# A change to a kernel

A Trainium2 kernel in raw Bass. Each change is traced through the code before it is run; then its result is given, and at the end why.

## The inputs

From the reference program:

~~~python
D_MODEL = 1024
BATCH = 1
SEQ = 1024
DEPTH = 2
GRID_W = 64
CTX_LEN = 256
W_CONV = D_MODEL
W_LRU = D_MODEL
W_EVEN = W_CONV + W_LRU
N_LRU_HEADS = 8
LRU_HEAD_DIM = W_LRU // N_LRU_HEADS
CONV_WIDTH = 31
CONV_PAD = (15, 15)
SHORT_CONV_WIDTH = 4
SHORT_CONV_PAD = (2, 1)
LRU_C = 8.0
W_POOL = 2 * D_MODEL
POOL_WINDOWS = (2, 4, 8, 16)
N_POOL_GROUPS = len(POOL_WINDOWS)
POOL_GROUP_DIM = W_POOL // N_POOL_GROUPS
N_EVEN = (DEPTH + 1) // 2
N_ODD = DEPTH // 2
RMS_EPS = 1e-6
LN_EPS = 1e-5
PLE_DIM = 256
N_MIXERS = 2
EPS = 1e-6
GLA_HEADS = 4
GLA_KEY_DIM = D_MODEL // 2
GLA_VAL_DIM = D_MODEL
GLA_DK = GLA_KEY_DIM // GLA_HEADS
GLA_DV = GLA_VAL_DIM // GLA_HEADS
GLA_GATE_RANK = 16
GLA_GATE_NORMALIZER = 16.0
GLA_CHUNK = 64
GLA_IN = 2 * GLA_KEY_DIM + 2 * GLA_VAL_DIM + GLA_GATE_RANK
FOX_HEADS = 16
FOX_WIDTH = D_MODEL
FOX_HD = FOX_WIDTH // FOX_HEADS
FOX_BLOCK = 128
FOX_IN = 4 * FOX_WIDTH + FOX_HEADS
N_GLA = (DEPTH + 1) // 2
N_FOX = DEPTH // 2
def setup_inputs(seed=0):
    out = dict(first_inputs(seed))
    for name, value in second_inputs(seed + 1).items():
        if name != "x":
            out[name + "_2"] = value
    return out
def setup_inputs(seed=0):
    import zlib
    import numpy as np
    out = dict(_drawn_inputs(seed))
    spreads = {}
    factors = {'ev_conv_b': 8.0,
     'ev_ln_g': 5.155,
     'ev_ln_b': 8.0,
     'ev_b_r': 8.0,
     'ev_b_i': 8.0,
     'od_scale': 2.907,
     'norm_mixer_2': 2.912,
     'gla_o_norm_2': 5.949,
     'fox_q_norm_2': 8.0,
     'fox_k_norm_2': 8.0,
     'ple_norm_2': 8.0,
     'final_norm_2': 2.715}
    for name, (base, spread) in spreads.items():
        noise = np.random.default_rng([zlib.crc32(name.encode()), seed]).standard_normal(out[name].shape)
        drawn = base * np.exp(spread * noise) if base else spread * noise
        out[name] = __import__('jax').numpy.asarray(drawn.astype(out[name].dtype))
    for name, factor in factors.items():
        out[name] = (out[name] * factor).astype(out[name].dtype)
    return out
~~~

## The kernel

This version passes the check below. Parts that the changes do not touch are left out, as marked.

~~~python
import numpy as np
import concourse.bass as bass
from concourse import mybir
F32, F32R, BF16 = mybir.dt.float32, mybir.dt.float32r, mybir.dt.bfloat16
ALU, ACT, AX = mybir.AluOpType, mybir.ActivationFunctionType, mybir.AxisListType
P = 128
D = 1024
T = 1024
C = 256
KT = D // P
TC = T + C
HALF = 512
TAPS, PAD = 31, 15
# ... lines 14 to 18 left out
KB = 1024
STREAMS = [
    ("w_even_in", 4, [1024, 1024, 1024, 512, 1024, 1024] * 2),
    ("w_even_out", 4, [1024] * 4),
# ... lines 23 to 27 left out
    ("w_gla_in", 4, [1024] * 6),
    ("w_gla_out", 4, [1024] * 2),
    ("w_ple_0", 8, [640, 640]),
    ("w_fox_gate", 1, [1024]),
    ("w_fox_in", 8, [1024] * 4),
# ... lines 33 to 38 stand in the diff
VEC = {}
_at = 0
for _name, _n in [("c", 16), ("mod_b", 48), ("norm_g", 16), ("conv_w", 8 * TAPS), ("conv_b", 8),
                  ("ln_g", 8), ("ln_b", 8), ("sconv_w", 32), ("sconv_b", 8), ("b_r", 16), ("b_i", 16),
                  ("lam", 16), ("od_scale", 16), ("final_g", 8), ("norm_mixer", 16), ("b_a", 4),
                  ("o_norm", 2), ("q_norm", 1), ("k_norm", 1), ("b_f", 1), ("ple_norm", 16),
                  ("final_norm", 8), ("rcount", 4 * ROW), ("ident", P), ("ones", P), ("heads", P)]:
# ... lines 46 to 48 left out
class Line:
# ... lines 50 to 55 left out
    def go(self, ins):
        ins.then_inc(self.sem, 1)
        self.k += 1
    def sync(self, back=0):
        self.eng.wait_ge(self.sem, self.base + (self.k - back))
    def repeat(self, times, steps, body):
        start = self.base + self.k
        with self.eng.Fori(0, times) as i:
            self.base, self.k = start + i * steps, 0
            body(i)
            assert self.k == steps, (self.k, steps)
        self.base, self.k = start + times * steps, 0
def build(nc, dram, out):
    base = (nc.sbuf_base + 31) // 32 * 32
    R0, R1, MISC = base + 32 * KB - 160, base + 96 * KB - 160, base + 160 * KB - 160
    assert MISC + 48 * KB <= nc.sbuf_usable_end, (MISC, nc.sbuf_usable_end)
    def sb(name, cols, at, dt=F32):
        return nc.alloc_sbuf_tensor_at("t_" + name, [P, cols], dt, offset=at)
    sems = {}
    def S(name):
        if name not in sems:
            sems[name] = nc.alloc_semaphore(name)
        return sems[name]
# ... lines 79 to 93 left out
    nsp8 = sb("nsp8", 16, sm + 640)
# ... lines 95 to 107 left out
    h_hi, h_lo = sb("h_hi", 8192, R0, F32R), sb("h_lo", 8192, R0 + 32 * KB, F32R)
    y_hi, y_lo = sb("y_hi", 8192, R1, F32R), sb("y_lo", 8192, R1 + 32 * KB, F32R)
    xr = sb("xr", 8192, MISC)
    xs_ = sb("rs", 1024, MISC + 32 * KB)
# ... lines 112 to 131 left out
    def V(name, j=0, n=1):
        return vec[:, bass.ds(VEC[name][0] + j, n)]
    ident, ones, heads = V("ident", 0, P), V("ones", 0, P), V("heads", 0, P)
    ps = nc.alloc_psum_tensor("ps", [P, 8, HALF], F32)
    def slot(s, cols=1024):
        return ps[:, 2 * s:2 * s + 2, :].rearrange("p a b -> p (a b)")[:, 0:cols]
# ... lines 138 to 140 left out
    def bank(b, lo=0, hi=HALF):
        return ps[:, b, lo:hi]
    def scratch(name, n, cols=1024):
        return nc.dram_tensor(name, [n * P, cols], F32, kind="Internal").ap()
    yb_hi_d, yb_lo_d, ga_d = scratch("yb_hi_d", 9), scratch("yb_lo_d", 9), scratch("ga_d", 8)
    x_d = scratch("x_d", 8)
    negc_d = nc.dram_tensor("negc_d", [16, 1024], F32, kind="Internal").ap()
    def tile(ap, m):
        return ap[bass.ds(m * P, P), :]
    def col(t, m, n=1024):
        return t[:, bass.ds(m * n, n)]
    first, n = {}, 0
    for name, times, widths in STREAMS:
        first[name] = n
        n += passes(name) * times * len(widths)
        assert len(widths) % 2 == 0 or times == 1
    TILES = n
    def wbuf(name, j):
        return (first[name] + j) % 2
    PHASES = ["start", "even_in", "even_out", "odd_a", "oout_a", "odd_b", "oout_b",
              "gla", "gout", "ple0", "fox", "fout", "ple1", "end"]
    def begin(eng, phase):
        k = PHASES.index(phase)
        if k:
            eng.wait_ge(S("phase_ended"), 3 * k)
    def end(eng):
# ... lines 167 to 187 stand in the diff
    pa, pb = sb("pa", 8 * 80, MISC + 40 * KB + 2560), sb("pb", 8 * 80, MISC + 40 * KB + 5120)
    qin, kin, kdec, cum, te = (sb(nm, T, MISC + 4 * i * KB) for i, nm in enumerate(["qin", "kin", "kdec", "cum", "te"]))
    vt = sb("vt", 2048, MISC + 20 * KB)
    kdt = sb("kdt", T, MISC + 28 * KB)
    att = sb("att", T, MISC + 32 * KB)
    st = sb("st", 2048, MISC + 36 * KB)
    cmask = sb("cmask", T, MISC + 44 * KB)
    alr = sb("alr", T, R1 + 60 * KB)
    osq = sb("osq", 2048, MISC)
    pair_buf = []
    for par in range(2):
        at = MISC + 16 * KB * par
        b = {nm_: sb(f"{nm_}{par}", T, at + 4 * KB * n, F32R) for n, nm_ in enumerate(["qh", "ql", "kh", "kl"])}
        b |= {nm_ + "_f": sb(f"{nm_}_f{par}", T, at + 4 * KB * n) for n, nm_ in enumerate(["qh", "ql", "kh", "kl"])}
# ... lines 202 to 221 left out
    MU = [(t, lo, min(lo + 4, t + 1)) for t in range(8) for lo in range(0, t + 1, 4)]
# ... lines 223 to 263 left out
    def _(sp):
# ... lines 265 to 275 left out
        def at_least(sem, v):
            if not isinstance(v, int) or v > 0:
                sp.wait_ge(S(sem), v)
                sp.sem_inc(S("sp_waited"), 1)
# ... lines 280 to 297 left out
        def load_tile(name, i, j, at, w, widths, before=0):
            sp.wait_ge(S("w_split"), first[name] + before + j + i * len(widths) + 1)
            if name == "w_fox_in":
                sp.sem_inc(S("sp_waited"), 1)
            b = wbuf(name, j)
            sp.dma_start(wst[b][:, 0:w],
                         dram[name][bass.ds(i * P, P), at:at + w]).then_inc(S(f"w_loaded{b}"), 16)
# ... lines 305 to 317 left out
        for name, times, widths in STREAMS:
            if name == "w_fox_in":
                fox_pair(0, widths)
                fox_pair(1, widths)
                with sp.Fori(0, times - 2) as i:
                    fox_pair(i + 2, widths)
                for c in range(2):
                    store_max(times - 1, c)
                    load_max(times - 1, c)
                continue
# ... lines 328 to 334 stand in the diff
        pool.sem_inc(S("w_split"), 2)
        pool.memset(tri[:, :], 0.0).then_inc(S("tri"), 1)
        pool.memset(idb[:, :], 0.0).then_inc(S("tri"), 1)
        pool.wait_ge(S("tri"), 2)
        pool.affine_select(out=tri[:, :], in_=tri[:, :], compare_op=ALU.is_ge, fill=-1e30, base=0,
# ... lines 340 to 342 left out
        def split_tile(name, i, j, w, widths, before):
            n = first[name] + before + j + i * len(widths)
            b = wbuf(name, j)
            if name == "w_gla_in" and j == 4:
                pool.wait_ge(S("g_att"), i + 1)
                for q in range(2):
                    pool.sem_inc(S("pool_begun"), 1)
# ... lines 350 to 356 left out
            pool.wait_ge(S("w_used"), n + 1)
            pool.sem_inc(S("pool_begun"), 1)
            pool.tensor_copy(wh[b][:, 0:w], wst[b][:, 0:w]).then_inc(S("w_high"), 1)
            pool.wait_ge(S("w_high"), n + 1)
            for q in range(4):
                c = slice(q * w // 4, (q + 1) * w // 4)
                pool.tensor_tensor(wl[b][:, c], wst[b][:, c], wh[b][:, c].bitcast(F32),
                                   ALU.subtract).then_inc(S("w_low"), 1)
            pool.wait_ge(S("w_low"), 4 * (n + 1))
            pool.sem_inc(S("w_split"), 1)
        for name, times, widths in STREAMS:
# ... lines 368 to 372 left out
    def _(pe):
# ... lines 374 to 383 left out
        def project(s, dst, hi, lo, kts=8, off=0, kt0=0, ready=None, chunks=None, start=True, stop=True,
                    ks=None):
            for k in ks or range(kts):
                w1, w2 = wtile(s, kts, off)[k]
                if ready:
                    ready(k)
                for c0, cn, o in chunks or [(0, HALF, dst[:, 0:HALF]), (HALF, HALF, dst[:, HALF:2 * HALF])]:
                    src = o[1:] if isinstance(o, tuple) else (hi, lo)
                    o = o[0] if isinstance(o, tuple) else o
                    stride = T if src[0] is not hc_hi else C
                    x1 = src[0][:, (kt0 + k) * stride + c0:(kt0 + k) * stride + c0 + cn]
                    x2 = src[1][:, (kt0 + k) * stride + c0:(kt0 + k) * stride + c0 + cn]
                    pe.matmul(o, w1, x1, start=start and k == 0, stop=False)
                    pe.matmul(o, w1, x2, start=False, stop=False)
                    last = pe.matmul(o, w2, x1, start=False, stop=stop and k == kts - 1)
            return last
        def take(name, i, j):
            per = len(next(w for nm, _, w in STREAMS if nm == name))
            pe.wait_ge(S("w_split"), first[name] + j + 3 + i * per)
# ... lines 403 to 410 left out
        def half_ready(name, c):
            return lambda k: pe.wait_ge(S("h_ready"), h_base(name, c) + k + 1)
        def half_stats(name, c):
# ... lines 414 to 416 left out
            if name == "oout_b":
                pe.matmul(bank(4 + c), ones, th(2), start=True, stop=True).then_inc(S("scaled_stats"), 1)
# ... lines 419 to 421 left out
        def out_by_halves(name, nm, ready, operand):
            base = first[nm]
            for c in range(2):
                for m in range(8):
# ... lines 426 to 432 left out
                    if t == 8:
                        project(wbuf(nm, t), None, *operand, chunks=pieces_, ready=r, ks=range(4))
                        half_stats(name, 0)
                        project(wbuf(nm, t), None, *operand, chunks=pieces_, ready=r, ks=range(4, 8))\
                            .then_inc(S("w_used"), 1)
                    else:
                        project(wbuf(nm, t), None, *operand, chunks=pieces_, ready=r).then_inc(S("w_used"), 1)
        def finish(name, after):
            pe.wait_ge(S("w_used"), first[after] + 2)
            end(pe)
            half_stats(name, 1)
        def two_tiles(name, after, tiles, evacuated):
            for c in range(2):
                evacuated(c)
                for k in range(KT):
                    for b, dst in tiles:
                        last = project(b, None, h_hi, h_lo, ks=(k,), chunks=[(c * HALF, HALF, bank(dst + c))],
                                       ready=half_ready(name, c) if b == tiles[0][0] else None)
                        if c == 1 and k == KT - 1:
                            last.then_inc(S("w_used"), 1)
                    if c == 0 and k == 1:
                        finish(name, after)
        pe.sem_inc(S("w_used"), 2)
        pe.wait_ge(S("silc"), 1)
        for c in range(NCHUNK + 1):
            if c == 3:
                stats(0, sq0)
                pe.wait_ge(S("cx_sq"), 1)
                pe.matmul(bank(5, 0, C), ones, cx_rs[:, :], start=True, stop=True).then_inc(S("cx_stats"), 1)
# ... lines 462 to 475 left out
                                        mrow[(c - 1) % 2][0:2, q * P:(q + 1) * P], ident[0:2, 0:2])
                last.then_inc(S("mod_turned"), 1)
        pe.wait_ge(S("mod_turned"), NCHUNK)
        end(pe)
        def even_head(i, q):
# ... lines 481 to 505 stand in the diff
                    pe.matmul(o, w1, u_hi[:, c0:c0 + cn], start=True, stop=False)
                    pe.matmul(o, w1, u_lo[:, c0:c0 + cn], start=False, stop=False)
                    last = pe.matmul(o, w2, u_hi[:, c0:c0 + cn], start=False, stop=True)
                if g < 3:
# ... lines 510 to 529 stand in the diff
        end(pe)
        begin(pe, "even_out")
        def out_pair(nm, i, parts, ring, tiles):
            j = 0
            for p_, (hi, lo, ready) in enumerate(parts):
                for q in range(2):
                    if p_ == 0:
                        pe.wait_ge(S(ring), 8 * out_pair.call[nm] + 2 * i + q + 1)
                    take(nm, i, j)
                    project(j % 2, slot(q), hi, lo, ready=ready if q == 0 else None, start=(p_ == 0),
                            stop=(p_ == len(parts) - 1)).then_inc(S("w_used"), 1)
                    j += 1
        out_pair.call = {"w_even_out": 0, "w_odd_out_a": 1, "w_odd_out_b": 2, "w_gla_out": 3, "w_fox_out": 4}
        for k in range(KT):
            pe.wait_ge(S("ln_sq"), k + 1)
            for b in range(2):
# ... lines 546 to 553 stand in the diff
        end(pe)
        def odd_groups(part):
            nm = "w_odd_in_" + "ab"[part]
            def group(i, chase=False):
                g = 2 * part + i
                act = lambda n: pe.wait_ge(S("o_act"), 8 * g + n)
                yev = lambda n: pe.wait_ge(S("o_y"), 4 * g + n)
                if chase:
# ... lines 562 to 564 left out
                    for k in range(KT):
                        for j in range(2):
                            last = project(j, slot(j), h_hi, h_lo, ks=(k,), ready=hready(1))
                            if k == KT - 1:
                                last.then_inc(S("w_used"), 1)
                for j in range(2 if chase else 0, 4):
                    (act, yev)[j % 2](7 + j // 2 if j % 2 == 0 else 3 + j // 2)
                    take(nm, i, j)
                    project(j % 2, slot(j), h_hi, h_lo).then_inc(S("w_used"), 1)
                for j in range(4):
# ... lines 575 to 577 left out
                    project(0, slot(a), h_hi, h_lo).then_inc(S("w_used"), 1)
# ... lines 579 to 582 left out
                    project(1, slot(b), d_hi, d_lo, kts=4).then_inc(S("w_used"), 1)
# ... lines 584 to 589 left out
            pe.wait_ge(S("w_used"), first["w_odd_out_" + "ab"[part]] + 2)
            end(pe)
        def out_phase(nm, ready, stat, after, operand=(y_hi, y_lo)):
            with pe.Fori(0, 4) as i:
                out_pair(nm, i, [(*operand, ready)], "x_added", 2)
            pe.wait_ge(S("w_used"), first[after] + 2)
# ... lines 596 to 633 left out
        def gla_head(i, begun=False):
# ... lines 635 to 663 left out
            for r in range(4):
                if r >= 2:
                    pe.wait_ge(S("g_st"), 16 * i + 4 * (r - 1) + 1)
                for c in range(4):
                    n = 4 * r + c
                    lo = 64 * (n % 2)
# ... lines 670 to 702 left out
        gla_head(0, begun=True)
# ... lines 704 to 709 left out
        def ple(r, before):
# ... lines 711 to 714 left out
            for c in range(2):
                for m in range(8):
# ... lines 717 to 734 left out
                    project(wbuf(nm, 1), None, h_hi, h_lo, kts=5, kt0=3, ready=lambda k: hr(k + 3), start=False,
                            chunks=piece).then_inc(S("w_used"), 1)
# ... lines 737 to 878 left out
    def _(act):
        line = Line(act, S("act_line"))
        A = act.activation
# ... lines 882 to 895 left out
        def squares_of(name, t, skip=()):
# ... lines 897 to 903 left out
            A(sq_half(t), xh(*divmod(t, 8)), ACT.Square).then_inc(S("half_sq"), 1)
        def half_rs2(c):
            act.wait_ge(S("rs2_in"), c + 1)
            line(A(th(3), th(3), ACT.Ln, bias=eps6[:, 0:1], scale=1.0 / D))
            A(th(3), th(3), ACT.Exp, scale=-0.5).then_inc(S("rs2"), 1)
        def half_high(name, c, k):
            n = h_base(name, c) + k
            act.wait_ge(S("n_scaled"), n + 1)
            A(hcol(h_hi, c, k), th(4 + k % 2), ACT.Copy).then_inc(S("n_high"), 1)
# ... lines 913 to 921 left out
        def high(r):
            act.wait_ge(S("stats"), r["stat"] + 1)
            rsqrt(xs_[:, :], slot(3), D, eps6).then_inc(S("rs"), 1)
            if r.get("op") is None:
                return
            for k in range(KT):
# ... lines 928 to 933 left out
                else:
                    A(col(h_hi, k), t[:, :], ACT.Copy).then_inc(S("n_high"), 1)
        act.wait_ge(S("vec_loaded"), 16)
        act.wait_ge(S("consts"), 1)
        A(silc[:, :], V("c", 0, 16), ACT.Silu).then_inc(S("silc"), 1)
        def mod_row(c):
# ... lines 940 to 942 left out
            A(mrow[c % 2][0:2, :], bank(2 + c % 2)[0:2, :], ACT.Copy).then_inc(S("mod_row"), 1)
        mod_row(0)
        mod_row(1)
        for k in range(KT):
# ... lines 947 to 949 left out
            A(squares[:, (k % 2) * T:(k % 2 + 1) * T], col(xr, k), ACT.Square).then_inc(S("x_sq"), 1)
        act.wait_ge(S("ctx_loaded"), 16)
        for k in range(KT):
            A(squares[:, (2 + k) * T:(2 + k) * T + C], ctxr[:, k * C:(k + 1) * C], ACT.Square).then_inc(S("c_sq"), 1)
        line(A(lt[0][:, :], V("lam", 0, 16), ACT.Abs))
        A(lt[0][:, :], lt[0][:, :], ACT.Exp, scale=-1.0).then_inc(S("lam_exp"), 1)
        act.wait_ge(S("stats"), 1)
        rsqrt(sq0[:, :], slot(3), D, eps6).then_inc(S("rs"), 1)
        act.wait_ge(S("cx_stats"), 1)
        rsqrt(cx_rs[:, :], bank(5, 0, C), D, eps6).then_inc(S("cx_rs"), 1)
        for c in range(2, 6):
            mod_row(c)
        for k in range(KT):
            act.wait_ge(S("n_scaled"), k + 1)
            A(col(h_hi, k), n_tmp[k % 3][:, :], ACT.Identity, bias=modv[:, 2 * k:2 * k + 1]).then_inc(S("n_high"), 1)
            if k in (2, 5, 7):
                mod_row(6 + (2, 5, 7).index(k))
        for c in range(9, NCHUNK):
            mod_row(c)
        act.wait_ge(S("c_scaled"), 1)
        A(hc_hi[:, :], ctxr[:, :], ACT.Copy).then_inc(S("c_high"), 1)
        act.wait_ge(S("c_high"), 1)
# ... lines 972 to 1042 stand in the diff
                act.wait_ge(S("ln_var"), k - 1)
            A(tmp[k % 2][:, :], col(uc, k), ACT.Square).then_inc(S("ln_sq"), 1)
        act.wait_ge(S("ln_var"), 8)
# ... lines 1046 to 1051 stand in the diff
                A(col(uc, k), col(uc, k), ACT.Silu, bias=V("ln_b", k), scale=V("ln_g", k)).then_inc(S("ln_silu"), 1)
            if 1 <= k <= KT:
                act.wait_ge(S("ya_gated"), k)
                A(col(y_hi, k - 1), col(uc, k - 1), ACT.Copy).then_inc(S("ya_high"), 1)
                if k + 1 < KT:
                    act.dma_start(tmp[(k - 1) % 2][:, :], tile(ga_d, k + 1)).then_inc(S(f"ga_loaded{(k - 1) % 2}"), 16)
            if k >= 2:
                act.wait_ge(S("ya_ready"), k - 1)
                act.dma_start(col(xr, k - 2), tile(dram["xT"], k - 2)).then_inc(S("x_in"), 16)
        def stored(m):
            act.wait_ge(S("x_new"), m + 1)
            act.dma_start(tile(x_d, m), col(xr, m)).then_inc(S("x_stored"), 16)
        with act.Fori(0, KT) as m:
            stored(m)
        act.sem_inc(S("o_act"), 8)
# ... lines 1067 to 1070 left out
        def odd_groups(part):
            nm = "w_odd_in_" + "ab"[part]
            def group(i):
                g = 2 * part + i
                w0 = first[nm] + 2
                ev = lambda ins: ins.then_inc(S("o_act"), 1)
                for j in range(4):
                    act.wait_ge(S("w_used"), w0 + j + 1 + i * 12)
# ... lines 1079 to 1084 left out
                    act.sem_inc(S("o_act"), 1)
                for j in range(4):
                    act.wait_ge(S("w_used"), w0 + 5 + 2 * j + i * 12)
# ... lines 1088 to 1093 left out
        def out_load(src):
            for k in range(KT):
                act.dma_start(col(xr, k), tile(src, k)).then_inc(S("x_in"), 16)
        begin(act, "odd_a")
        odd_groups(0)
        def out_phase(r, name, store=True):
            begin(act, name)
            out_load(x_d)
            if store:
                def stored(m):
                    act.wait_ge(S("x_new"), 8 * r + m + 1)
                    act.dma_start(tile(x_d, m), col(xr, m)).then_inc(S("x_stored"), 16)
# ... lines 1106 to 1139 left out
        def gla_head(i):
            wu = lambda n: act.wait_ge(S("w_used"), first["w_gla_in"] + 2 + n + 6 * i)
# ... lines 1142 to 1347 left out
    def _(dve):
        line = Line(dve, S("dve_line"))
        TT_, TS, STT = dve.tensor_tensor, dve.tensor_scalar, dve.scalar_tensor_tensor
# ... lines 1351 to 1356 left out
        for k in range(KT):
# ... lines 1358 to 1364 left out
            dve.sem_inc(S("x_sq_used"), 1)
        dve.sem_inc(S("sq_ready"), 1)
# ... lines 1367 to 1370 left out
        dve.sem_inc(S("cx_sq"), 1)
# ... lines 1372 to 1382 left out
        line(STT(out=lt[2][:, :], in0=lt[2][:, :], scalar=2.0, in1=lt[1][:, :], op0=ALU.mult, op1=ALU.add))
# ... lines 1384 to 1396 left out
        def normalize(stat, op, gain=None, layer=None, bufs=tmp, rs=xs_):
            dve.wait_ge(S("rs"), stat + 1)
            for k in range(KT + 2):
                if k < KT:
                    t = bufs[k % 3]
                    if k >= 3:
                        dve.wait_ge(S("h_ready"), 8 * op + k - 2)
# ... lines 1404 to 1406 left out
                if k >= 1 and k <= KT:
                    dve.wait_ge(S("n_high"), 8 * op + k)
                    t, hi, lo = bufs[(k - 1) % 3][:, :], col(h_hi, k - 1).bitcast(F32), col(h_lo, k - 1)
                    if layer is None:
                        ins = TT_(lo, t, hi, ALU.subtract)
                    else:
                        ins = STT(out=lo, in0=t, scalar=mod(layer, 0, 0, k - 1), in1=hi, op0=ALU.add, op1=ALU.subtract)
                    ins.then_inc(S("h_ready"), 1)
            dve.wait_ge(S("h_ready"), 8 * op + 8)
        normalize(0, 0, layer=0, bufs=n_tmp, rs=sq0)
        dve.wait_ge(S("cx_rs"), 1)
        c3 = ctxr[:, :].rearrange("p (k c) -> p k c", c=C)
        line(TT_(c3, c3, cx_rs[:, :].rearrange("p (o c) -> p o c", o=1).to_broadcast((P, KT, C)), ALU.mult))
        for k in range(KT):
            c = ctxr[:, k * C:(k + 1) * C]
            line.go(TS(c, c, gsc[:, 8 + k:9 + k], mod(0, 1, 0, k), ALU.mult, ALU.add))
        line.sync()
        dve.sem_inc(S("c_scaled"), 1)
        mod_layer(1)
        dve.wait_ge(S("c_high"), 1)
        line(TT_(hc_lo[:, :], ctxr[:, :], hc_hi[:, :].bitcast(F32), ALU.subtract))
        end(dve)
# ... lines 1429 to 1502 stand in the diff
            if k < KT:
                dve.wait_ge(S("ln_silu"), k + 1)
                dve.wait_ge(S(f"ga_loaded{k % 2}"), 16 * (k // 2 + 1))
                TT_(col(uc, k), col(uc, k), tmp[k % 2][:, :], ALU.mult).then_inc(S("ya_gated"), 1)
            if k >= 1:
                dve.wait_ge(S("ya_high"), k)
                TT_(col(y_lo, k - 1), col(uc, k - 1), col(y_hi, k - 1).bitcast(F32), ALU.subtract)\
                    .then_inc(S("ya_ready"), 1)
        def residual(r, gate, name, last):
            if last:
                line(dve.memset(xs_[:, :], 0.0))
            def two(i):
                for q in range(2):
                    m = 2 * i + q
                    w = first[name] + 2 + (4 * i + 3 + q if name == "w_even_out" else 2 * i + q + 1)
                    dve.wait_ge(S("w_used"), w)
                    dve.wait_ge(S("x_in"), 128 * (r + 1))
                    if gate is None:
                        TT_(col(xr, m), slot(q), col(xr, m), ALU.add).then_inc(S("x_added"), 1)
                    else:
                        STT(out=col(xr, m), in0=slot(q), scalar=gate(m), in1=col(xr, m), op0=ALU.mult,
                            op1=ALU.add).then_inc(S("x_added"), 1)
                    dve.wait_ge(S("x_added"), 8 * r + m + 3)
                    dve.sem_inc(S("x_new"), 1)
# ... lines 1527 to 1530 left out
            if last:
                dve.sem_inc(S("sq_ready"), 1)
        def p_split(r):
            dve.wait_ge(S("p_loaded"), 32 * (r + 1))
            line(dve.tensor_copy(p_hi, pf))
            TT_(p_lo, pf, p_hi.bitcast(F32), ALU.subtract).then_inc(S("p_split"), 1)
        def half_scaled(name, c, k, factor, by):
            n = h_base(name, c)
            dve.wait_ge(S("h_ready"), n + k - 1)
            STT(out=th(4 + k % 2), in0=xh(c, k), scalar=factor, in1=by, op0=ALU.mult, op1=ALU.mult)\
                .then_inc(S("n_scaled"), 1)
        def half_low(name, c, k):
            n = h_base(name, c) + k
            dve.wait_ge(S("n_high"), n + 1)
            TT_(hcol(h_lo, c, k), th(4 + k % 2), hcol(h_hi, c, k).bitcast(F32), ALU.subtract)\
                .then_inc(S("h_ready"), 1)
        def half_rs(name, c):
            dve.wait_ge(S("half_rs"), 2 * NORM[name] + c + 1)
        def half_square(name, c, m, acc, scaled=None):
# ... lines 1550 to 1557 left out
            dve.sem_inc(S("half_sq_used"), 1)
        def half_residual(name, nm, c, m, gate):
            t = 8 * c + m
            dve.wait_ge(S("w_used"), first[nm] + 2 + t + 1)
# ... lines 1562 to 1697 left out
        def gla_head(i):
            wu = lambda n: dve.wait_ge(S("w_used"), first["w_gla_in"] + 2 + n + 6 * i)
# ... lines 1700 to 1789 left out
        def next_low(n, par, j):
            B = pair_buf[par]
            raw, hi, lo = (("ql_f", "qh", "ql"), ("kl_f", "kh", "kl"))[j]
# ... lines 1793 to 1798 left out
        def maxima(n, j, like):
            t, lo, hi = MU[j]
# ... lines 1801 to 1916 left out
def _streams(a):
    w = _tiles(a["ev_w_in"][0])
    va, vg, ga, xb, gb = (w[8 * k:8 * k + 8] for k in range(5))
# ... lines 1920 to 1941 left out
    for n, src in (("w_gla_out", "gla_w_out_2"), ("w_fox_out", "fox_w_out_2")):
# ... lines 1943 to 1969 left out
    for name, (_, n) in VEC.items():
# ... lines 1971 to 1988 left out
~~~

## The check

Each version is built for the chip and then run in the instruction-level simulator with its race detector on. The run must end, and the outputs must be finite and agree with the reference within bounds. A version can fail by a data race, a semaphore race, a deadlock, NaN or inf, wrong values, a read of memory that it has not written, or a refusal by the build. The simulator fills memory that was never written with NaN and refuses most reads of bytes that still belong to an earlier tile.

## Change 1, to the kernel above

~~~diff
--- before.py
+++ after.py
@@ -33,6 +33,7 @@
     ("w_fox_out", 4, [1024] * 2),
     ("w_ple_1", 8, [640, 640]),
 ]
+EVEN_AT = [sum(STREAMS[0][2][:6 * q + j]) for q in range(2) for j in (0, 2, 1, 3, 4, 5)]
 BY_HALF = ("w_odd_out_b", "w_gla_out", "w_ple_0", "w_fox_out", "w_ple_1")
 def passes(name):
     return 2 if name in BY_HALF else 1
@@ -167,21 +168,23 @@
         eng.sem_inc(S("phase_ended"), 1)
     hc_hi, hc_lo = sb("hc_hi", 2048, R1, F32R), sb("hc_lo", 2048, R1 + 8 * KB, F32R)
     L0 = R1 + 16 * KB
-    u = sb("u", TC, L0)
+    tt = [sb("tt0", TC, L0 + 7 * 5120), sb("tt1", TC, L0)]
+    u = sb("u", TC, MISC + 32 * KB)
     u_hi, u_lo = sb("u_hi", TC, L0 + 5120, F32R), sb("u_lo", TC, L0 + 2 * 5120, F32R)
-    yb_hi, yb_lo = sb("yb_hi", T, L0 + 5120, F32R), sb("yb_lo", T, L0 + 2 * 5120, F32R)
-    a2 = sb("a2", TC, L0 + 5120)
-    gb = sb("gb", T, L0 + 2 * 5120)
+    a2 = [sb(f"sqa{d}", TC, L0 + (1 + d) * 5120) for d in range(2)]
     ra = [sb(f"ra{d}", TC, L0 + (3 + 2 * d) * 5120) for d in range(2)]
     ii = [sb(f"ii{d}", TC, L0 + (4 + 2 * d) * 5120) for d in range(2)]
-    tt = [sb("tt0", TC, L0 + 7 * 5120), sb("tt1", TC, MISC + 32 * KB)]
-    sg = sb("sg", T, L0 + 8 * 5120)
-    acc1 = sb("acc1", T, L0 + 8 * 5120 + 4096)
+    gb = sb("gb", T, L0 + 8 * 5120)
+    yb = sb("yb", T, L0 + 8 * 5120 + 4096)
+    yb_lo = sb("yb_lo", T, L0 + 8 * 5120 + 4096, F32R)
     uc = sb("uc", 8192, MISC)
     XB0, XBC = 2, 2 + T + 1 + 2
     xbp = sb("xbp", XBC + C + 1, MISC + 32 * KB + 5120)
     upad = sb("upad", T + 2 * PAD, MISC + 32 * KB + 5120 + 5152)
     assert 4 * (XBC + C + 1) <= 5152 and 5120 + 5152 + 4 * (T + 2 * PAD) <= 16 * KB
+    yb_hi = xbp[:, XB0:XB0 + T].bitcast(F32R)
+    CONV = [(j, 0) for j in range(7)] + [(j, (j + 1) % 2) for j in range(8, TAPS)] + [(7, 1)]
+    CONV.insert(7, CONV.pop())
     d_hi, d_lo = sb("d_hi", 4096, MISC, F32R), sb("d_lo", 4096, MISC + 16 * KB, F32R)
     gs = [sb(f"gs{i}", T, MISC + (32 + 4 * i) * KB) for i in range(2)]
     up = sb("up", 8 * 80, MISC + 40 * KB)
@@ -328,7 +331,8 @@
             for half in range(passes(name)):
                 with sp.Fori(0, times) as i:
                     for j, w in enumerate(widths):
-                        load_tile(name, i, j, sum(widths[:j]), w, widths, half * times * len(widths))
+                        load_tile(name, i, j, sum(widths[:j]) if name != "w_even_in" else EVEN_AT[j], w, widths,
+                                  half * times * len(widths))
         sp.wait_ge(S("out_stored"), 16 * 5)
     @block.gpsimd
     def _(pool):
@@ -481,25 +485,26 @@
             h = 2 * i + q
             j = 6 * q
             nm = "w_even_in"
-            evac = lambda n: pe.wait_ge(S("e_evac"), 8 * h + n)
+            evac = lambda n, of=0: pe.wait_ge(S("e_evac"), 8 * (h + of) + 8 + n)
             used = lambda ins: ins.then_inc(S("w_used"), 1)
-            full = lambda dst, c: [(0, HALF, dst[:, 0:HALF]), (HALF, HALF, dst[:, HALF:2 * HALF])] + \
-                ([(0, C, (c, hc_hi, hc_lo))] if c is not None else [])
-            evac(6)
+            lower, upper = (lambda sl: [(0, HALF, slot(sl)[:, 0:HALF])]), (lambda sl: [(HALF, HALF, slot(sl)[:, HALF:T])])
+            evac(7, -1)
             take(nm, i, j)
-            used(project(j % 2, slot(0), h_hi, h_lo, chunks=full(slot(0), bank(6, 0, C)),
-                         ready=lambda k: pe.wait_ge(S("h_ready"), k + 1)))
-            evac(7)
+            project(j % 2, slot(0), h_hi, h_lo, ready=lambda k: pe.wait_ge(S("h_ready"), k + 1))
+            evac(8, -1)
+            used(project(j % 2, None, None, None, chunks=[(0, C, (bank(2, 0, C), hc_hi, hc_lo))]))
             take(nm, i, j + 1)
-            used(project((j + 1) % 2, slot(1), h_hi, h_lo))
-            evac(8)
+            project((j + 1) % 2, None, h_hi, h_lo, chunks=upper(1))
+            evac(1)
+            used(project((j + 1) % 2, None, h_hi, h_lo, chunks=lower(1)))
             take(nm, i, j + 2)
+            pe.wait_ge(S("e_uc"), h + 1)
             used(project(j % 2, slot(2), h_hi, h_lo))
             take(nm, i, j + 3)
             pe.wait_ge(S("e_ul"), h + 1)
-            for g, (sl, b, wait) in enumerate([(0, 7, lambda: evac(9)), (1, 6, lambda: pe.wait_ge(S("e_va"), h + 1)),
-                                               (2, 7, lambda: evac(11)), (0, 6, lambda: evac(12))]):
-                wait()
+            for g in range(4):
+                sl, b = g % 2, 6 + g % 2
+                evac(1 + g)
                 w1 = wh[(j + 3) % 2][:, g * P:(g + 1) * P]
                 w2 = wl[(j + 3) % 2][:, g * P:(g + 1) * P]
                 for o, c0, cn in ((slot(sl)[:, 0:HALF], 0, HALF), (slot(sl)[:, HALF:T], HALF, HALF), (bank(b, 0, C), T, C)):
@@ -510,20 +515,20 @@
                     last.then_inc(S("e_gate"), 1)
             used(last)
             take(nm, i, j + 4)
-            evac(12)
-            used(project(j % 2, slot(1), h_hi, h_lo))
+            evac(5)
+            used(project(j % 2, slot(0), h_hi, h_lo))
             take(nm, i, j + 5)
-            evac(13)
-            used(project((j + 1) % 2, slot(2), h_hi, h_lo))
+            evac(6)
+            used(project((j + 1) % 2, slot(1), h_hi, h_lo))
         begin(pe, "even_in")
         with pe.Fori(0, 4) as i:
             even_head(i, 0)
             even_head(i, 1)
-        pe.wait_ge(S("e_evac"), 72)
+        pe.wait_ge(S("e_evac"), 8 * 8 + 7)
         for k in range(KT):
-            pe.wait_ge(S("e_uc"), k + 1)
+            pe.wait_ge(S("e_uc"), k + 2)
             for b in range(2):
-                last = pe.matmul(bank(6 + b), ones, uc[:, k * T + b * HALF:k * T + (b + 1) * HALF],
+                last = pe.matmul(bank(b), ones, uc[:, k * T + b * HALF:k * T + (b + 1) * HALF],
                                  start=(k == 0), stop=(k == KT - 1))
         last.then_inc(S("ln_sum"), 1)
         pe.wait_ge(S("w_used"), first["w_even_out"] + 2)
@@ -546,8 +551,13 @@
                 last = pe.matmul(bank(6 + b), ones, tmp[k % 2][:, b * HALF:(b + 1) * HALF],
                                  start=(k == 0), stop=(k == KT - 1))
             last.then_inc(S("ln_var"), 1)
+        def yb_ready(k):
+            if k < KT - 1:
+                pe.wait_ge(S("yb_loaded"), 32 + k // 4 * 32)
+            else:
+                pe.wait_ge(S("e_yl"), 8)
         with pe.Fori(0, 4) as i:
-            out_pair("w_even_out", i, [(h_hi, h_lo, lambda k: pe.wait_ge(S("yb_loaded"), 32 + k // 4 * 32)),
+            out_pair("w_even_out", i, [(h_hi, h_lo, yb_ready),
                                        (y_hi, y_lo, lambda k: pe.wait_ge(S("ya_ready"), k + 1))], "x_added", 4)
         pe.wait_ge(S("w_used"), first["w_odd_in_a"] + 2)
         stats(1)
@@ -972,71 +982,80 @@
         end(act)
         begin(act, "even_in")
         act.sem_inc(S("e_evac"), 8)
-        act.sem_inc(S("ga_stored"), 16)
-        def even_head(h):
+        def even_head(i):
+            h = 0 if i is None else i + 1
             w0 = first["w_even_in"] + 2
             wu = lambda n: act.wait_ge(S("w_used"), w0 + n + 6 * h)
             ev = lambda ins: ins.then_inc(S("e_evac"), 1)
             wu(1)
+            if i is not None:
+                act.wait_ge(S("yb_stored"), 32 * i + 32)
+            A(xbp[:, XB0:XB0 + T], slot(0), ACT.Copy)
+            A(xbp[:, XBC:XBC + C], bank(2, 0, C), ACT.Copy)
+            w, b = V("sconv_w", 8 * 2 + h), V("sconv_b", h)
+            A(u[:, 0:T], slot(0), ACT.Identity, scale=w, bias=b)
+            ev(A(u[:, T:TC], bank(2, 0, C), ACT.Identity, scale=w, bias=b))
+            wu(2)
+            act.wait_ge(S("e_uc"), h + 1)
+            ev(A(upad[:, PAD:PAD + T], slot(1), ACT.Sigmoid))
             act.wait_ge(S("e_u"), h + 1)
-            A(xbp[:, XB0:XB0 + T], slot(0), ACT.Copy)
-            ev(A(xbp[:, XBC:XBC + C], bank(6, 0, C), ACT.Copy))
-            store_yb(h)
-            act.wait_ge(S("e_u"), h + 2)
-            act.wait_ge(S("yb_stored"), 32 * h + 32)
             A(u_hi[:, :], u[:, :], ACT.Copy).then_inc(S("e_uh"), 1)
-            wu(3)
-            act.wait_ge(S("ga_stored"), 16 * h + 16)
-            ev(A(sg[:, :], slot(2), ACT.Sigmoid))
-            act.wait_ge(S("e_lru"), h + 1)
             for g in range(4):
                 d = g // 2
                 if g < 3:
                     act.wait_ge(S("e_gate"), 3 * h + g + 1)
                 else:
                     wu(4)
+                if g % 2 == 0:
+                    act.wait_ge(S("e_lru"), 3 * h + d + 1)
                 buf, bias = (ra, ii)[g % 2][d], V(("b_r", "b_i")[g % 2], 8 * d + h)
-                sl, b = ((0, 7), (1, 6), (2, 7), (0, 6))[g]
-                A(buf[:, 0:T], slot(sl), ACT.Sigmoid, bias=bias)
-                ev(A(buf[:, T:TC], bank(b, 0, C), ACT.Sigmoid, bias=bias))
+                A(buf[:, 0:T], slot(g % 2), ACT.Sigmoid, bias=bias)
+                ev(A(buf[:, T:TC], bank(6 + g % 2, 0, C), ACT.Sigmoid, bias=bias))
+            act.wait_ge(S("e_lru"), 3 * h + 3)
+            if i is not None:
+                A(yb_hi, yb[:, :], ACT.Copy).then_inc(S("e_yh"), 1)
             act.wait_ge(S("e_evac"), 8 * h + 14)
             for d in range(2):
                 line.go(A(tt[d][:, :], ra[d][:, :], ACT.Tanh, scale=sp8[:, bass.ds(8 * d + h, 1)]))
             line.sync()
             for d in range(2):
-                line(A(ra[d][:, :], ra[d][:, :], ACT.Exp, scale=nsp8[:, bass.ds(8 * d + h, 1)]))
-                if d == 1:
-                    wu(5)
-                    ev(A(gb[:, :], slot(1), ACT.Silu))
-                    wu(6)
-                    act.wait_ge(S("e_va"), h + 1)
-                    ev(A(sg[:, :], slot(2), ACT.Silu))
-                    act.wait_ge(S("e_q"), 2 * h + 1)
-                A(a2[:, :], ra[d][:, :], ACT.Square).then_inc(S("e_a2"), 1)
+                line.go(A(ra[d][:, :], ra[d][:, :], ACT.Exp, scale=nsp8[:, bass.ds(8 * d + h, 1)]))
+            for d in range(2):
+                line.sync(1 - d)
+                A(a2[d][:, :], ra[d][:, :], ACT.Square).then_inc(S("e_a2"), 1)
+            if i is not None:
+                store_yb(i)
+            wu(5)
+            ev(A(gb[:, :], slot(0), ACT.Silu))
+            wu(6)
+            if i is not None:
+                act.wait_ge(S("yb_stored"), 32 * i + 64)
+            ev(A(yb[:, :], slot(1), ACT.Silu))
             for d in range(2):
                 act.wait_ge(S("e_q"), 2 * h + d + 1)
                 A(tt[d][:, :], tt[d][:, :], ACT.Sqrt).then_inc(S("e_sqrt"), 1)
             act.wait_ge(S("e_evac"), 8 * h + 16)
-            act.dma_start(tile(ga_d, h), sg[:, :]).then_inc(S("ga_stored"), 16)
-        def store_yb(h):
-            act.wait_ge(S("e_lru"), h + 1)
-            act.dma_start(tile(yb_hi_d, h), yb_hi[:, :].bitcast(F32)).then_inc(S("yb_stored"), 16)
-            act.dma_start(tile(yb_lo_d, h), yb_lo[:, :].bitcast(F32)).then_inc(S("yb_stored"), 16)
-        line.repeat(8, 4, even_head)
+            act.dma_start(tile(ga_d, h), yb[:, :]).then_inc(S("ga_stored"), 16)
+        def store_yb(i):
+            act.wait_ge(S("e_yh"), i + 1)
+            act.dma_start(tile(yb_hi_d, i), yb_hi.bitcast(F32)).then_inc(S("yb_stored"), 16)
+            act.wait_ge(S("e_yl"), i + 1)
+            act.dma_start(tile(yb_lo_d, i), yb_lo[:, :].bitcast(F32)).then_inc(S("yb_stored"), 16)
+        act.sem_inc(S("yb_stored"), 32)
+        even_head(None)
+        line.repeat(7, 4, even_head)
         def load_yb(k0, k1):
             for dst, src in ((h_hi, yb_hi_d), (h_lo, yb_lo_d)):
                 act.dma_start(dst[:, k0 * T:k1 * T].bitcast(F32).rearrange("p (k t) -> p k t", k=k1 - k0),
-                              src[(k0 + 1) * P:(k1 + 1) * P, :].rearrange("(k p) t -> p k t", p=P))\
+                              src[k0 * P:k1 * P, :].rearrange("(k p) t -> p k t", p=P))\
                     .then_inc(S("yb_loaded"), 16)
         act.wait_ge(S("w_used"), first["w_even_out"] + 2)
         act.wait_ge(S("yb_stored"), 32 * 8)
         load_yb(0, KT // 2)
-        store_yb(8)
+        load_yb(KT // 2, KT - 1)
         end(act)
         begin(act, "even_out")
-        act.wait_ge(S("yb_stored"), 32 * 9)
-        load_yb(KT // 2, KT)
-        act.wait_ge(S("ga_stored"), 16 * 9)
+        act.wait_ge(S("ga_stored"), 16 * 8)
         for k in range(KT):
             act.wait_ge(S("ln_centered"), k + 1)
             if k >= 2:
@@ -1046,6 +1065,8 @@
         for k in range(2):
             act.dma_start(tmp[k][:, :], tile(ga_d, k)).then_inc(S(f"ga_loaded{k}"), 16)
         rsqrt(xs_[:, :], slot(3), D, eps5).then_inc(S("ln_rs"), 1)
+        act.wait_ge(S("e_lru"), 27)
+        A(col(h_hi, 7), yb[:, :], ACT.Copy).then_inc(S("e_yh"), 1)
         for k in range(KT + 2):
             if k < KT:
                 act.wait_ge(S("ln_scaled"), k + 1)
@@ -1429,74 +1450,94 @@
         begin(dve, "even_in")
         line.go(dve.memset(xbp[:, :], 0.0))
         line.go(dve.memset(upad[:, :], 0.0))
-        line.go(dve.memset(yb_hi[:, :].bitcast(F32), 0.0))
-        line.go(dve.memset(yb_lo[:, :].bitcast(F32), 0.0))
         line.sync()
-        dve.sem_inc(S("e_u"), 1)
-        dve.sem_inc(S("e_lru"), 1)
-        def even_head(h):
+        dve.sem_inc(S("e_lru"), 3)
+        dve.sem_inc(S("e_uc"), 1)
+        def scan(d):
+            for lo, hi, init in ((T, TC, 0.0), (0, T, tt[d][:, TC - 1:TC] if d == 0 else tt[d][:, T:T + 1])):
+                f = slice(lo, hi) if d == 0 else (slice(hi - 1, lo - 1, -1) if lo else slice(hi - 1, None, -1))
+                line(dve.tensor_tensor_scan(out=tt[d][:, f], data0=ra[d][:, f], data1=tt[d][:, f],
+                                            initial=init, op0=ALU.mult, op1=ALU.add))
+            dve.sem_inc(S("e_lru"), 1)
+        def result(h):
+            dve.wait_ge(S("ga_stored"), 16 * h + 16)
+            dve.wait_ge(S("e_evac"), 8 * h + 15)
+            line(TT_(yb[:, :], tt[0][:, 0:T], tt[1][:, 0:T], ALU.add))
+            TT_(yb[:, :], yb[:, :], gb[:, :], ALU.mult).then_inc(S("e_lru"), 1)
+        def even_head(i):
+            h = 0 if i is None else i + 1
             dve.wait_ge(S("e_evac"), 8 * h + 9)
-            for j in range(4):
+            for j in (0, 1, 3):
                 w = V("sconv_w", 8 * j + h)
                 for o, n in ((0, T), (T, C)):
                     s = xbp[:, (XB0 if o == 0 else XBC) - 2 + j:(XB0 if o == 0 else XBC) - 2 + j + n]
                     if j >= 1:
                         line.sync(1)
-                    if j == 0:
-                        line.go(TS(u[:, o:o + n], s, w, V("sconv_b", h), ALU.mult, ALU.add))
-                    else:
-                        line.go(STT(out=u[:, o:o + n], in0=s, scalar=w, in1=u[:, o:o + n], op0=ALU.mult, op1=ALU.add))
+                    line.go(STT(out=u[:, o:o + n], in0=s, scalar=w, in1=u[:, o:o + n], op0=ALU.mult, op1=ALU.add))
             line.sync()
             dve.sem_inc(S("e_u"), 1)
+            if i is not None:
+                scan(0)
             dve.wait_ge(S("e_uh"), h + 1)
             TT_(u_lo[:, :], u[:, :], u_hi[:, :].bitcast(F32), ALU.subtract).then_inc(S("e_ul"), 1)
+            if i is not None:
+                scan(1)
+                result(i)
             dve.wait_ge(S("e_evac"), 8 * h + 10)
-            TT_(upad[:, PAD:PAD + T], slot(1), sg[:, :], ALU.mult).then_inc(S("e_va"), 1)
-            dve.wait_ge(S("e_va"), h + 1)
-            for j in range(TAPS):
-                o = col(uc, h) if j % 2 == 0 else acc1[:, :]
+            dve.wait_ge(S("w_used"), first["w_even_in"] + 2 + 3 + 6 * h)
+            line(TT_(upad[:, PAD:PAD + T], slot(2), upad[:, PAD:PAD + T], ALU.mult))
+            acc, begun, last = [slot(2), slot(3)], [False, False], 0
+            for n, (j, a) in enumerate(CONV):
                 s, w = upad[:, j:j + T], V("conv_w", 8 * j + h)
-                if j == 0:
-                    line.go(TS(o, s, w, V("conv_b", h), ALU.mult, ALU.add))
-                elif j == 1:
-                    line.go(TS(o, s, w, None, ALU.mult))
+                if not begun[a]:
+                    if a == 1:
+                        dve.wait_ge(S("e_evac"), 8 * h + 14)
+                    line.go(TS(acc[a], s, w, None, ALU.mult) if a else TS(acc[a], s, w, V("conv_b", h), ALU.mult, ALU.add))
                 else:
-                    line.sync(1)
-                    line.go(STT(out=o, in0=s, scalar=w, in1=o, op0=ALU.mult, op1=ALU.add))
+                    line.sync(0 if a == last else 1)
+                    o = acc[a] if a or any(b == 0 for _, b in CONV[n + 1:]) else col(uc, h)
+                    line.go(STT(out=o, in0=s, scalar=w, in1=acc[a], op0=ALU.mult, op1=ALU.add))
+                begun[a], last = True, a
+                if n in LRU_AT:
+                    LRU_AT[n](h, i)
             line.sync()
-            TT_(col(uc, h), col(uc, h), acc1[:, :], ALU.add).then_inc(S("e_uc"), 1)
+            TT_(col(uc, h), col(uc, h), acc[1], ALU.add).then_inc(S("e_uc"), 1)
+        def times_u(h, i):
+            for d in range(2):
+                line.go(TT_(ii[d][:, :], ii[d][:, :], u[:, :], ALU.mult))
+        def low(h, i):
+            if i is not None:
+                dve.wait_ge(S("e_yh"), i + 1)
+                TT_(yb_lo[:, :], yb[:, :], yb_hi.bitcast(F32), ALU.subtract).then_inc(S("e_yl"), 1)
+        def q(h, i):
             for d in range(2):
                 dve.wait_ge(S("e_a2"), 2 * h + d + 1)
-                STT(out=tt[d][:, :], in0=a2[:, :], scalar=1.0, in1=tt[d][:, :], op0=ALU.add, op1=ALU.mult)\
+                STT(out=tt[d][:, :], in0=a2[d][:, :], scalar=1.0, in1=tt[d][:, :], op0=ALU.add, op1=ALU.mult)\
                     .then_inc(S("e_q"), 1)
-                line.go(TT_(ii[d][:, :], ii[d][:, :], u[:, :], ALU.mult))
+        def drive(h, i):
             line.sync()
             for d in range(2):
                 dve.wait_ge(S("e_sqrt"), 2 * h + d + 1)
-                line(TT_(tt[d][:, :], tt[d][:, :], ii[d][:, :], ALU.mult))
-                for lo, hi, init in ((T, TC, 0.0), (0, T, ii[d][:, TC - 1:TC] if d == 0 else ii[d][:, T:T + 1])):
-                    f = slice(lo, hi) if d == 0 else (slice(hi - 1, lo - 1, -1) if lo else slice(hi - 1, None, -1))
-                    line(dve.tensor_tensor_scan(out=ii[d][:, f], data0=ra[d][:, f], data1=tt[d][:, f],
-                                                initial=init, op0=ALU.mult, op1=ALU.add))
-            line(TT_(tt[0][:, 0:T], ii[0][:, 0:T], ii[1][:, 0:T], ALU.add))
-            dve.wait_ge(S("e_evac"), 8 * h + 15)
-            line(TT_(tt[0][:, 0:T], tt[0][:, 0:T], gb[:, :], ALU.mult))
-            line(dve.tensor_copy(yb_hi[:, :], tt[0][:, 0:T]))
-            TT_(yb_lo[:, :], tt[0][:, 0:T], yb_hi[:, :].bitcast(F32), ALU.subtract).then_inc(S("e_lru"), 1)
-        line.repeat(8, 8 + TAPS + 2 + 6 + 3, even_head)
-        dve.wait_ge(S("e_lru"), 9)
-        line.sync()
+                line.go(TT_(tt[d][:, :], tt[d][:, :], ii[d][:, :], ALU.mult))
+        LRU_AT = {7: times_u, 12: low, 18: q, 28: drive}
+        even_head(None)
+        line.repeat(7, 6 + 4 + 1 + 1 + TAPS + 4, even_head)
+        for d in range(2):
+            scan(d)
         end(dve)
         begin(dve, "even_out")
         dve.sem_inc(S("x_added"), 2)
         dve.wait_ge(S("ln_sum"), 1)
-        line(TS(xs_[:, :], slot(3), 1.0 / D, None, ALU.mult))
+        line(TS(xs_[:, :], slot(0), 1.0 / D, None, ALU.mult))
         for k in range(KT):
             TT_(col(uc, k), col(uc, k), xs_[:, :], ALU.subtract).then_inc(S("ln_centered"), 1)
+        result(7)
         dve.wait_ge(S("ln_rs"), 1)
         def scale_ln(k):
             TT_(col(uc, k), col(uc, k), xs_[:, :], ALU.mult).then_inc(S("ln_scaled"), 1)
         scale_ln(0)
+        dve.wait_ge(S("e_yh"), 8)
+        TT_(col(h_lo, 7), yb[:, :], col(h_hi, 7).bitcast(F32), ALU.subtract).then_inc(S("e_yl"), 1)
         for k in range(KT + 1):
             if k + 1 < KT:
                 scale_ln(k + 1)
~~~

### Trace

1. Hunks in order.
- `EVEN_AT` is added and the SP load uses it: tiles 1 and 2 of each six are swapped.
- Buffers: `tt1` at L0, `u` at MISC+32K, `a2[0]`/`a2[1]` over `u_hi`/`u_lo`, `gb` and `yb`/`yb_lo` at the end of R1, `yb_hi` as a view of `xbp`. `CONV` is a new tap order.
- PE `even_head`: context in bank 2, gates in slots 0/1 plus banks 6/7, last tiles in slots 0/1, `ln_sum` in banks 0/1. `yb_ready` waits on `e_yl`.
- ACT: head 0 peeled, `u` seeded by ACT, `e_yh`/`e_yl` added, `yb_stored`/`ga_stored` rebased, h_hi column 7 written in even_out.
- DVE: initial `e_u` increment removed, `e_lru` +3, `e_uc` +1, scans delayed by a head, conv accumulators in slots 2/3.

2. Space. The R1 use ends at 16384 + 8*5120 + 4096 + 4096 = 65536 bytes, exactly the 64 KiB of R1. `u` takes MISC+32K to +37K, where `xbp` starts. Closed.

3. Weights. The order (0,2,1,3,4,5) swaps two widths of 1024. New tile 1 is sent through Sigmoid, and tile 2 multiplies it in `slot(2) * upad`. The old code had `sg` from tile 2 and the value from tile 1, so the roles agree. The first tile's two `project` calls carry only one `used`, and so does the second's pair. Counts stay six per head (the gate tile once).

4. `e_evac`. It starts at 8, with 8 events per head: u/xb 1, sigmoid 2, gates 3 to 6, gb 7, yb 8. `evac(7,-1)` needs 8h+7, the previous slot(0) Silu; `evac(8,-1)` guards bank 2. The upper half uses bank 3; bank 2 is rewritten only after `evac(1)`. Gates need `evac(1+g)`: g=2 waits for event 3 (gate 0), g=3 for event 4. Banks 6/7 held acc 1 of the prior head, finished by `e_uc`, which PE awaits. Closed.

5. Can head 0 of ACT start safely? The DVE does
`begin(dve, "even_in")`, `line.go(dve.memset(xbp[:, :], 0.0))`, the upad memset, `line.sync()`, then `e_lru` +3 and `e_uc` +1. ACT in head 0 does `wu(1)`, skips the `yb_stored` wait as `i is None`, then issues `A(xbp[:, XB0:XB0 + T], slot(0), ACT.Copy)`. Before the change, ACT had `act.wait_ge(S("e_u"), h + 1)` here, met for h=0 by `dve.sem_inc(S("e_u"), 1)` placed after the memsets' sync. Both that increment and that position of the wait are gone.

6. Is the order carried through PE instead? `wu(1)` means `w_used` >= 3. For tile 0 PE passes `begin`, `evac(7,-1)` (8 from ACT alone), `take` (`w_split`, from pool), `h_ready` (k+1 at most 8, posted by DVE in the start phase), and `evac(8,-1)`. The phase barrier needs DVE's end of "start", which precedes the memset. PE's first wait for anything DVE posts after the memset is `e_uc` before tile 2. The printed part of `split_tile` waits only on `w_used`, `w_high`, `w_low` at this tile; a few of its lines and of the start of `sp` are left out. ACT's first such wait is `act.wait_ge(S("e_uc"), h + 1)`, after its xbp writes. So the memset of `xbp` columns 0..1284 and ACT's writes of 2..1025 and 1029..1284 have no printed edge between them. A late memset would also zero the data. This is a write-write race in SBUF, only in head 0. By contrast upad is protected, since its Sigmoid follows the `e_uc` wait.

7. Later heads for xbp: at head h=i+1, `yb_stored` >= 32i+32 covers the store of i-1 (32 initially, 32 per head). `low(i)` reads `yb_hi`, and `store_yb(i)` awaits `e_yl` i+1 before the next head. The view 2..1025 leaves the zero pads 0,1 and 1026..1028 alone. Closed.

8. `u`: ACT rewrites it in head h+1 after having waited `e_q` 2h+2 in head h, which follows `times_u` and the `line.sync`s after it. `a2` over `u_hi`/`u_lo`: ACT waited `wu(4)`, so PE is done with them; the next `u_hi` write follows `e_q`. Closed.

9. `e_lru`: 3 initially; head 1 adds scan(0)=4, scan(1)=5, result(0)=6. ACT needs 4 before ra0, 5 before ra1, 6 before the yb cast. Head 7 ends at 24; trailing scans give 25, 26, and result(7) 27, which even_out awaits. `result` waits for `ga_stored` 16h+16, so yb is free; ACT's Silu into yb waits for 32i+64, both stores of i. Closed.

10. DVE line count in a repeated head: 6 sconv, 4 scans, 1 result, 1 upad, 31 taps, 2 times_u, 2 drive = 47, matching 6+4+1+1+31+4. CONV has 7+23+1 = 31 entries, and (7,1) lands at index 7. Index 8 is also on accumulator 1 and gets sync(0); later ones alternate and get sync(1). At n=29, accumulator 0 goes to `col(uc, h)`; n=30 is accumulator 1. Each STT has one PSUM tensor input, as does the final add, within the Trainium skill's PSUM page limit. Outputs are fp32.

11. Deadlock: gate 3's evacuation (8h+14) needs the scans, which DVE issues before its conv wait; `e_yh` is issued before tanh and `low` is at n=12; q at 18 needs `e_a2`, which does not need the conv. The last-tile work waits on evac 5/6 only. No cycle.

12. Even_out: `yb_stored` reaches 32+7*32 = 256 = 32*8; loads cover columns 0 to 6, column 7 comes from ACT/DVE with `e_yl` 8. `ga_stored` 128 matches. y_lo column 7 shares bytes with yb, but the DVE low subtraction for h_lo column 7 is issued earlier and the y write waits on `ya_high`, which ACT posts after a wait on `ya_gated`, incremented by DVE after that subtraction. The placement of `tmp` is left out.

13. Ranking: the one fault found is step 5, met at the first head, where ACT's copy into `xbp` has no order against the DVE memset. In time the memset is likely over long before PE finishes tile 0, so values would probably be right, but a detector that follows semaphore edges reports it. The forecast is a data race on `xbp`.

Verdict before the run: it fails with a data race (chance of passing: 20 in 100).

### Result

The version failed with a data race.

~~~text
RaceCondition: Single-core race (core 0)
WRITE(t_xbp_109) without proper synchronization with prior op WRITE(t_xbp_109) which is DVE instruction #78, but this WRITE is only synchronized with DVE instructions through #77.
Prior Instruction I-13507 : DVE Memset wait:S[phase_ended]>=3 out=[dt.float32@t_xbp_109_set:[[1286, 128], [1, 1286]]] mode=Const constant=0  update:S[dve_line]++1
Current Instruction I-11320 : ACT Activation wait:S[w_used]>=3 out=[dt.float32@t_xbp_109_set+2:[[1286, 128], [1, 1024]]] in=[dt.float32@ps_set:[[4096, 128], [1, 1024]], 0, 1, 0] func=ActivationFunctionType.Copy 
~~~

## Trying a fix

Step 5 of the trace found this fault. DVE instruction #78 is the `t_xbp_109` memset, waiting on `phase_ended` >= 3. ACT's copy into column 2 waits only on `w_used` >= 3 and knows DVE through #77. The repair awaits `e_lru` 3 once. Separately, `yb_loaded` 32 could count mixed, back-to-back loads.

~~~diff
--- before.py
+++ after.py
@@ -554,5 +554,5 @@
         def yb_ready(k):
             if k < KT - 1:
-                pe.wait_ge(S("yb_loaded"), 32 + k // 4 * 32)
+                pe.wait_ge(S("yb_loaded"), 64)
             else:
                 pe.wait_ge(S("e_yl"), 8)
@@ -1043,4 +1043,5 @@
             act.dma_start(tile(yb_lo_d, i), yb_lo[:, :].bitcast(F32)).then_inc(S("yb_stored"), 16)
         act.sem_inc(S("yb_stored"), 32)
+        act.wait_ge(S("e_lru"), 3)
         even_head(None)
         line.repeat(7, 4, even_head)
~~~

DVE posts `e_lru` 3 after syncing both memsets and needs nothing from ACT's first head, so the wait orders the copy without a cycle. Later `e_lru` increments follow on DVE. Four loads add 64 to `yb_loaded`, all issued by ACT before even_out, so PE's wait counts every one. No space or line total changes. The left-out placement of `tmp` and a fault hidden behind this early stop remain the risks. Chance of passing: 77 in 100.

The patched version passed the check.

The pass confirms that waiting for `e_lru` 3 cures the reported race; the patched version was not run on a chip. The `yb_loaded` hunk was not tested alone, so no run shows its need. By the printed code, though, the second pair's increments are ordered neither after PE's wait for 32 nor after the first pair's increments, so a count of 32 does not show that columns 0 to 3 have landed. With 64, PE also waits for the second pair of loads before those columns; a semaphore for each pair would avoid that. The rest of the change stays.

## Why change 1 failed

The earlier kernel was protected by `act.wait_ge(S("e_u"), h + 1)`, met in the first head by the DVE increment after the memsets' `line.sync()`. The change removed that increment and moved the wait below the copies. The deciding rule, from the Trainium skill's architecture page, is that engines synchronize only through semaphores. A chip has no order here either, and a late memset would zero projected data.

The trace in hindsight. The forecast was right. Steps 5 and 6 decided it by finding the lost `e_u` edge and following `w_used` back through PE; the message settles the doubt over the left-out pool and `sp` lines.

Step 6 is false in "columns 0..1284": 1029 + 256 + 1 = 1286 columns, so 0 to 1285. Step 11 is false in "waits on evac 5/6 only": each of those tiles also has a `take`, which waits on `w_split`.

Step 12 counted `yb_stored` correctly but never tested `yb_loaded`. Two `load_yb` calls issue four DMAs of 16 on it, 64 in all, against a first wait of 32. The skill's DMA page names the hazard of DMAs in flight sharing a semaphore; the patched version counts all four. The timing remark in step 13 is a guess.

To carry over. When a start-up increment is dropped or a wait moves below a buffer's first write, trace the first iteration's waits back to every earlier access to that buffer on another engine, a start-up memset included. When DMA batches that share a semaphore are in flight together, check that an intermediate wait cannot be met by the later batch.
